# A change to a kernel

A Trainium2 kernel in Tile. Each change is traced through the code before it is run; then its result is given, and at the end why.

## The inputs

From the reference program:

~~~python
D_MODEL = 1024
BATCH = 1
SEQ = 1024
DEPTH = 1
MIX_WIDTH = D_MODEL
GLA_WIDTH = MIX_WIDTH // 2
CONV_WIDTH = MIX_WIDTH - GLA_WIDTH
GLA_HEADS = 4
GLA_DV = GLA_WIDTH // GLA_HEADS
GLA_DK = GLA_DV // 2
GLA_KEY_WIDTH = GLA_HEADS * GLA_DK
GATE_RANK = 16
GATE_TAU = 16.0
CHUNK = 64
CONV_GROUPS = 8
CONV_K = 3
D_FF = 2816
EPS = 1e-6
SPLIT_SIZES = (GLA_KEY_WIDTH,
               GLA_KEY_WIDTH,
               GLA_WIDTH,
               GLA_WIDTH,
               GATE_RANK,
               CONV_WIDTH,
               CONV_WIDTH,
               CONV_WIDTH)
SPLIT_POINTS = tuple(int(v) for v in np.cumsum(SPLIT_SIZES)[:-1])
PROJ_WIDTH = int(sum(SPLIT_SIZES))
kernel_name = "hymba_style_gla_shortconv_macaron"
_drawn_inputs = setup_inputs
def setup_inputs(seed: int = 0) -> dict:
    key = jax.random.key(seed)
    ks = jax.random.split(key, 20)
    f32 = jnp.float32
    def nrm(k, shape, fan_in):
        return jax.random.normal(k, shape, f32) * (fan_in ** -0.5)
    def gain(k, shape):
        return 1.0 + 0.02 * jax.random.normal(k, shape, f32)
    return {
        "x": jax.random.normal(ks[0], (BATCH, SEQ, D_MODEL), f32),
        "ffn1_norm": gain(ks[1], (DEPTH, D_MODEL)),
        "ffn1_w_gate": nrm(ks[2], (DEPTH, D_MODEL, D_FF), D_MODEL),
        "ffn1_w_up": nrm(ks[3], (DEPTH, D_MODEL, D_FF), D_MODEL),
        "ffn1_w_down": nrm(ks[4], (DEPTH, D_FF, D_MODEL), D_FF),
        "mix_norm": gain(ks[5], (DEPTH, D_MODEL)),
        "w_in": nrm(ks[6], (DEPTH, D_MODEL, PROJ_WIDTH), D_MODEL),
        "w_a2": nrm(ks[7], (DEPTH, GATE_RANK, GLA_KEY_WIDTH), GATE_RANK),
        "b_a": 0.01 * jax.random.normal(ks[8], (DEPTH, GLA_KEY_WIDTH), f32),
        "gla_out_norm": gain(ks[9], (DEPTH, GLA_DV)),
        "conv_w": nrm(ks[10], (DEPTH, CONV_K, CONV_WIDTH), CONV_K),
        "w_out": nrm(ks[11], (DEPTH, MIX_WIDTH, D_MODEL), MIX_WIDTH),
        "ffn2_norm": gain(ks[12], (DEPTH, D_MODEL)),
        "ffn2_w_gate": nrm(ks[13], (DEPTH, D_MODEL, D_FF), D_MODEL),
        "ffn2_w_up": nrm(ks[14], (DEPTH, D_MODEL, D_FF), D_MODEL),
        "ffn2_w_down": nrm(ks[15], (DEPTH, D_FF, D_MODEL), D_FF),
        "final_norm": gain(ks[16], (D_MODEL,)),
    }
def setup_inputs(seed=0):
    import zlib
    import numpy as np
    out = dict(_drawn_inputs(seed))
    spreads = {}
    factors = {'ffn1_norm': 4.558,
     'b_a': 23.446,
     'gla_out_norm': 34.388,
     'ffn2_norm': 8.0,
     'final_norm': 8.177}
    for name, (base, spread) in spreads.items():
        noise = np.random.default_rng([zlib.crc32(name.encode()), seed]).standard_normal(out[name].shape)
        drawn = base * np.exp(spread * noise) if base else spread * noise
        out[name] = __import__('jax').numpy.asarray(drawn.astype(out[name].dtype))
    for name, factor in factors.items():
        out[name] = (out[name] * factor).astype(out[name].dtype)
    return out
~~~

## The kernel

This version passes the check below. Parts that the changes do not touch are left out, as marked.

~~~python
from collections import deque
from contextlib import ExitStack
import numpy as np
import concourse.bass as bass
import concourse.tile as tile
from concourse import mybir
from concourse._compat import with_exitstack
F32 = mybir.dt.float32
F32R = mybir.dt.float32r
I32 = mybir.dt.int32
AF = mybir.ActivationFunctionType
ALU = mybir.AluOpType
P = 128
D = 1024
T = 1024
KT = D // P
HALF = 512
DFF = 2816
NF = DFF // P
H = 4
DK = 64
LEVELS = (64, 32, 16, 8, 4, 2, 1)
EPS = 1e-6
TAU = 16.0
GRP = {"q": 0, "k": 1, "g": 2, "u": 4, "b": 6, "c": 8}
OPS = {1: ("L11", "R11"), 2: ("L12", "R21"), 3: ("L22", "S4"), 4: ("T4", "R22"),
       5: ("T1", "S1"), 6: ("T2", "S2"), 7: ("T3", "S3")}
UPS = (1, 5, 6, 2, 7, 3, 4)
DOWN = (1, 2, 6, 3, 7, 5, 4)
PASSES = ((0, 0), (0, 1), (1, 0))
@with_exitstack
def trunk(ctx: ExitStack, tc: tile.TileContext, a, out):
    nc = tc.nc
    ctx.enter_context(nc.allow_non_contiguous_dma(reason="small layouts"))
    cp = ctx.enter_context(tc.tile_pool(name="cp", bufs=1))
    wp = ctx.enter_context(tc.tile_pool(name="wp", bufs=1))
    xp = ctx.enter_context(tc.tile_pool(name="xp", bufs=1, side="right"))
    rp = ctx.enter_context(tc.tile_pool(name="rp", bufs=1, side="right"))
    hp = ctx.enter_context(tc.tile_pool(name="hp", bufs=4))
    uid = [0]
    def nm(s):
        uid[0] += 1
        return f"{s}_{uid[0]}"
    BUFS = {"wo": 5, "wr": 4, "wt": 2, "ao": 3, "t2": 14}
    WIDE = {"wo": 1024, "wr": 1024, "ao": 1024, "t2": 512}
    def room(tag, name, dt=F32):
        return (wp if tag in ("wo", "ao") else rp).tile([P, WIDE[tag]], dt, tag=tag, bufs=BUFS[tag], name=nm(name))
    def t2(name):
        return room("t2", name)
    V, G, S = nc.vector, nc.gpsimd, nc.scalar
    def sub(eng, o, x, y):
        eng.tensor_tensor(o, x, y, op=ALU.subtract)
    def add(eng, o, x, y):
        eng.tensor_tensor(o, x, y, op=ALU.add)
    def split(src, hi, lo, eng=None):
        S.copy(hi, src)
        sub(eng or V, lo, src, hi.bitcast(F32))
    def operand(tag, name, src, eng=None):
        t = room(tag, name, F32R)
        split(src, t[:, 0:512], t[:, 512:1024], eng)
        return t
    used = {"wo": 0, "wr": 0, "wt": 0}
    todo, ready = deque(), {}
    def room_for(tag):
        def take():
            if used[tag] >= BUFS[tag]:
                return False
            used[tag] += 1
            return True
        return take
    def always():
        return True
    def pump(n=None):
        while todo and n != 0:
            n = n and n - 1
            tag, step = todo[0]
            if not tag():
                return
            todo.popleft()
            step()
    def free(tag, n=1):
        used[tag] -= n
        assert used[tag] >= 0
    def need(key):
        if key not in ready:
            pump()
        return ready[key]
    def plan(key, src, order):
        st = {}
        where = {"L11": (0, 0), "T1": (0, 0), "L21": (0, 1), "T3": (0, 1), "L22": (1, 0), "L12": (1, 1)}
        left = {0: {"T1", "T3"}, 1: {"L22", "L12"}, "t": {"T4"}}
        def at(name):
            if name in ("T2", "T4"):
                return st["t"]
            i, c = where[name]
            return st[i][:, c * 512:(c + 1) * 512]
        def part(name):
            def go():
                ready[key, name] = operand("wo", "w", at(name))
                for i, s in left.items():
                    if name in s:
                        s.remove(name)
                        if not s:
                            free("wt" if i == "t" else "wr")
            todo.append((room_for("wo"), go))
        def sums(i):
            def go():
                if i == 2:
                    st["t"] = t2("T")
                x, y = {1: ("L21", "L11"), 2: ("L22", "T1"), 3: ("L22", "L21"), 4: ("L12", "T2")}[i]
                sub(V if i in (2, 4) else G, at(f"T{i}"), at(x), at(y))
            todo.append((room_for("wt") if i == 2 else always, go))
        load(st, src)
        part("L11")
        for i in (1, 2, 3):
            sums(i)
        for p in order[1:]:
            part(OPS[p][0])
            if p == 6:
                sums(4)
    def load(st, src):
        def go(i):
            st[i] = room("wr", "raw")
            nc.sync.dma_start(out=st[i], in_=src[i])
        for i in range(2):
            todo.append((room_for("wr"), lambda i=i: go(i)))
    def plan_plain(key, src, order, home=None, when=None):
        st = {}
        def part(n, name, i, c):
            def go():
                x = st[i][:, c * 512:(c + 1) * 512]
                if home:
                    if n == 0:
                        st["home"] = home()
                    t = st["home"][:, n, :]
                    split(x, t[:, 0:512], t[:, 512:1024])
                    ready[key, name] = t
                else:
                    ready[key, name] = operand("wo", "w", x)
                if name in ("L22", "L12" if order[1] == "L21" else "L21"):
                    free("wr")
            todo.append((when or room_for("wo"), go))
        load(st, src)
        where = {"L11": (0, 0), "L12": (1, 1), "L21": (0, 1), "L22": (1, 0)}
        for n, name in enumerate(order):
            part(n, name, *where[name])
    def plan_unit(src):
        st = {}
        key = ("u", units[0])
        units[0] += 1
        def load():
            st[0] = room("wr", "raw")
            nc.sync.dma_start(out=st[0], in_=src)
        def high():
            st[1] = room("wo", "whi", F32R)
            S.copy(st[1], st[0])
        def low():
            lo = room("wo", "wlo", F32R)
            sub(V, lo, st[0], st[1].bitcast(F32))
            free("wr")
            ready[key] = (st[1], lo)
        todo.extend([(room_for("wr"), load), (room_for("wo"), high), (room_for("wo"), low)])
    units, taken = [0], [0]
    def take():
        u = need(("u", taken[0]))
        taken[0] += 1
        return u
    def retire():
        free("wo", 2)
    clock, later = [0.0], []
    def spawn(gen, wait=0.0):
        later.append([clock[0] + wait, gen])
    def tick(us):
        pump()
        clock[0] += us
        for e in list(later):
            if e[0] <= clock[0]:
                w = next(e[1], None)
                if w is None:
                    later.remove(e)
                else:
                    e[0] = clock[0] + w
    def finish():
        while later:
            tick(100.0)
    nhalf = cp.tile([P, 4], F32, name="nhalf")
    V.memset(nhalf, -0.5)
    warm = cp.tile([P, 1], F32, name="warm")
    S.activation(warm, nhalf[:, 0:1], AF.Silu)
    ones = cp.tile([P, P], F32, name="ones")
    V.memset(ones, 1.0)
    ident = cp.tile([P, P], F32, name="ident")
    gains = cp.tile([P, 4, KT], F32, name="gains")
    w_a1 = cp.tile([P, KT, 16], F32, name="w_a1")
    xs = [xp.tile([P, T], F32, tag=f"x{k}", name=f"x{k}") for k in range(KT)]
    def xh(k, n):
        return xs[k][:, n * HALF:(n + 1) * HALF]
    tiny = ctx.enter_context(tc.tile_pool(name="tiny", bufs=2))
    ctx.enter_context(tc.tile_pool(name="pad", bufs=1)).tile([P, 16], F32, name="pad")
    def rstd_of(ss, n):
        ms = tiny.tile([P, 4], F32, tag="ms", name=nm("ms"))
        G.tensor_scalar_add(ms[:, :n], ss[:, :n], EPS)
        r = tiny.tile([P, 4], F32, tag="rs", name=nm("rs"))
        G.tensor_tensor(r[:, :n], ms[:, :n], nhalf[:, :n], op=ALU.pow)
        return r
    class Norm:
        def __init__(self, c, w=HALF, chain=None):
            self.c, self.w, self.n, self.chain, self.sums = c, w, w // P, chain, []
        def x(self, k):
            return xs[k][:, self.c:self.c + self.w]
        def square(self, k):
            q = t2("sq")[:, :self.w]
            S.activation(q, self.x(k), AF.Square, scale=D ** -0.5)
            return q
        def add(self, k):
            q, sums = self.square(k), self.sums
            if k < 1 + (self.chain is None):
                sums.append(q)
            elif self.chain:
                add(self.chain, sums[0], sums[0], q)
            else:
                i = k % 2 if k < 6 else 0
                add((V, G)[i], sums[i], sums[i], q)
                if k == 6:
                    add(V, sums[0], sums[0], sums.pop())
        def stat(self, st, q, start, stop):
            for j in range(self.n):
                nc.tensor.matmul(st[j], q[:, j * P:(j + 1) * P], ones[:, 0:2], start=start, stop=stop)
        def fin(self, bank, keep=True, waits=(2.7, 1.3), fill=lambda: None):
            n = self.n
            st = bank("st")
            self.stat([st[:, 2 * j:2 * j + 2] for j in range(n)], self.sums[0], True, True)
            ss = tiny.tile([P, 8], F32, tag="st", name=nm("ss"))
            fill()
            V.tensor_scalar_add(ss[:, 0:2 * n], st[:, 0:2 * n], EPS)
            r = tiny.tile([P, 4], F32, tag="rs", name=nm("rs"))
            G.tensor_tensor(r[:, :n], ss.rearrange("p (j c) -> p j c", c=2)[:, :n, 0], nhalf[:, :n], op=ALU.pow)
            fill()
            yield waits[0]
            dg = t2("dg")[:, :self.w]
            V.tensor_tensor(dg.rearrange("p (j c) -> p j c", j=n), ident.unsqueeze(1).to_broadcast([P, n, P]),
                            r[:, :n].unsqueeze(2).to_broadcast([P, n, P]), op=ALU.mult)
            yield waits[1]
            rp = bank("rb")[:, :self.w]
            nc.tensor.matmul(rp, ones, dg, start=True, stop=True)
            self.r = rp
            if keep:
                self.r = t2("rb")[:, :self.w]
                S.copy(self.r, rp)
            fill()
        def raw(self, o, g, k):
            V.scalar_tensor_tensor(o, self.x(k), gains[:, g, k:k + 1], self.r, op0=ALU.mult, op1=ALU.mult)
    def product(ps, lt, r, start):
        n, last = 0, 3 * len(r) - 1
        for k, rk in enumerate(r):
            for i, j in PASSES:
                c = 512 * i + k * P
                nc.tensor.matmul(ps, lt[:, c:c + P], rk[j], start=(start and n == 0), stop=(n == last),
                                 skip_group_check=True)
                n += 1
    def part_of(lt, j):
        return lt[:, j * P:(j + 1) * P], lt[:, 512 + j * P:512 + (j + 1) * P]
    class Ffn:
        def __init__(self, i, g):
            self.i, self.g = i, g
            self.raws, self.h, self.acts, self.pool, self.start = {}, {}, {}, None, None
        def weights(self):
            w, wd = a[f"ffn{self.i}_w"], a[f"ffn{self.i}_wd"]
            by_k = ("L11", "L21", "L12", "L22")
            plan_plain((self.i, "f", 0), w[0], by_k)
            plan_plain((self.i, "f", 1), w[1], by_k, lambda: self.place("S3", [P, 4, 1024]), lambda: self.pool is not None)
            for f in range(2, NF):
                plan((self.i, "f", f), w[f], UPS)
                if f % 2 == 0:
                    plan((self.i, "d", f // 2 - 1), wd[f // 2 - 1], DOWN)
            plan_plain((self.i, "d", NF // 2 - 1), wd[NF // 2 - 1], ("L11", "L12", "L21", "L22"))
        def left(self, item, p):
            return need(((self.i,) + item, OPS[p][0]))
        def bank(self, i):
            return self.pp.tile([P, 512], F32, tag=f"B{i}", name=nm("ps"))
        def bank_norm(self, s):
            return self.bank({"st": 7, "rb": 6}[s])
        def place(self, s, shape=[P, 2, 4, HALF]):
            if s in ("S2", "S3", "S4"):
                return self.pool.tile(shape, F32R, tag=s, name=nm(s))
            return hp.tile(shape, F32R, tag="h", name=nm(s))
        def right(self, name, s):
            self.h[name] = self.place(s)
        def part(self, s, k, src):
            split(src, self.h[s][:, 0, k, :], self.h[s][:, 1, k, :])
        def half0(self, norm):
            raws, prev = self.raws, None
            for i in range(9):
                q, k = divmod(i, 4)
                if i < 8:
                    if k == 0:
                        self.right(("R11", "R21")[q], "R")
                    if q == 0:
                        if k < 3:
                            t = room("ao", "hraw")
                            raws[0, k], raws[1, k] = t[:, 0:512], t[:, 512:1024]
                        else:
                            raws[0, k], raws[1, k] = t2("hraw"), t2("hraw")
                    norm.raw(raws[q, k], self.g, i)
                if prev:
                    self.part(*prev)
                    yield 1.3
                prev = ("R11", "R21")[q % 2], k, raws.get((q, k))
        def half1(self, norm):
            raws = self.raws
            self.right("R12", "S4")
            self.right("R22", "R")
            r = {}
            for q in range(2):
                for k in range(4):
                    r[q, k] = t2("hraw")
                    norm.raw(r[q, k], self.g, 4 * q + k)
                    self.part(("R12", "R22")[q], k, r[q, k])
                yield 3.0
            self.right("S1", "R")
            self.right("S2", "S2")
            for k in range(4):
                add(V, r[1, k], r[0, k], r[1, k])
                self.part("S1", k, r[1, k])
                sub(V, r[1, k], r[1, k], raws[0, k])
                self.part("S2", k, r[1, k])
                sub(G, raws[0, k], raws[0, k], r[0, k])
                sub(G, raws[1, k], raws[1, k], r[1, k])
                yield 3.0
        def half1_end(self):
            for q in range(2):
                self.right(("S3", "S4")[q], ("S3", "S4")[q])
                for k in range(4):
                    self.part(("S3", "S4")[q], k, self.raws[q, k])
                    if k % 2:
                        yield 2.7
            self.raws.clear()
        def r_of(self, s):
            t = self.h[s]
            return [(t[:, 0, k, :], t[:, 1, k, :]) for k in range(4)]
        def plain(self):
            for n in range(2):
                for f in range(2):
                    pss = [self.bank(4 * n + 2 * f + m) for m in range(2)]
                    for q in range(2):
                        lts = [need(((self.i, "f", f), f"L{m + 1}{q + 1}")) for m in range(2)]
                        for k, rk in enumerate(self.r_of(f"R{q + 1}{n + 1}")):
                            for m in range(2):
                                for t, (i, j) in enumerate(PASSES):
                                    c = 512 * i + k * P
                                    nc.tensor.matmul(pss[m], lts[m][:, c:c + P], rk[j],
                                                     start=(q == 0 and k == 0 and t == 0),
                                                     stop=(q == 1 and k == 3 and t == 2))
                            if k < 3:
                                tick(1.36)
                        if q:
                            sg = t2("sg")
                            S.activation(sg, pss[0], AF.Silu)
                            V.tensor_tensor(sg, sg, pss[1], op=ALU.mult)
                            self.acts[f] = self.acts.get(f, ()) + (sg,)
                        if n and f == 0:
                            free("wo", 2)
                        tick(1.36)
        def ups(self, f, pre=None):
            b = 4 * (f % 2)
            st = {"a": b, "b": b + 1, "c": b + 2, "e": b + 3}
            def bk(s):
                st[s] = self.bank(st[s])
                return st[s]
            for p in UPS:
                lt, r = self.left(("f", f), p), self.r_of(OPS[p][1])
                if p == 1:
                    product(bk("a"), lt, r, True)
                    S.copy(bk("b"), st["a"])
                elif p == 5:
                    product(bk("e"), lt, r, True)
                    p5 = t2("p5")
                    S.copy(p5, st["e"])
                elif p == 6:
                    product(st["b"], lt, r, False)
                    S.copy(bk("c"), st["b"])
                elif p == 2:
                    product(st["a"], lt, r, False)
                    u0 = t2("act")
                    S.activation(u0, st["a"], AF.Silu)
                elif p == 7:
                    product(st["c"], lt, r, False)
                    u1 = t2("act")
                    add(V, u1, st["c"], p5)
                elif p == 3:
                    product(st["b"], lt, r, False)
                    add(V, st["b"], st["b"], p5)
                    V.tensor_tensor(u0, u0, st["b"], op=ALU.mult)
                else:
                    product(st["c"], lt, r, False)
                    g1 = t2("sg")
                    S.activation(g1, st["c"], AF.Silu)
                    V.tensor_tensor(u1, u1, g1, op=ALU.mult)
                free("wo")
                tick(2.72)
                if pre and p in (6, 7):
                    next(pre, None)
            self.acts[f] = (u0, u1)
        def xadd(self, d, n, ps):
            V.scalar_tensor_tensor(xh(d, n), ps, 0.5, xh(d, n), op0=ALU.mult, op1=ALU.add)
        def pre(self, g):
            (r11, r12), (r21, r22) = self.acts.pop(2 * g), self.acts.pop(2 * g + 1)
            s1, s2 = t2("S1"), t2("S2")
            def op(x):
                return lambda: operand("ao", "act", x)
            self.rights = rs = []
            rs += [op(r11)(), op(r21)()]
            yield
            add(V, s1, r12, r22)
            sub(V, s2, s1, r11)
            sub(G, r21, r21, s2)
            sub(G, r12, r11, r12)
            rs += [op(s2)(), op(r21), op(r12), op(s1), op(r22)]
            yield
        def down(self, g):
            a0, b0 = [0, 3, 1, 2], [4, 7, 5, 6]
            av, bv = {}, {}
            for n, p in enumerate(DOWN):
                lt, rt = self.left(("d", g), p), self.rights[n]
                r = [(rt[:, 0:512], rt[:, 512:1024])]
                for j in range(4):
                    l4 = part_of(lt, j)
                    if p == 1:
                        av[j] = self.bank(a0[j])
                        self.prod1(av[j], l4, r, True)
                        bv[j] = self.bank(b0[j])
                        S.copy(bv[j], av[j])
                    elif p == 2:
                        self.prod1(av[j], l4, r, False)
                        self.xadd(j, 0, av[j])
                    elif p == 6:
                        self.prod1(bv[j], l4, r, False)
                        av[j] = self.bank(a0[j])
                        S.copy(av[j], bv[j])
                    elif p == 3:
                        self.prod1(bv[j], l4, r, False)
                        self.xadd(4 + j, 0, bv[j])
                    elif p == 7:
                        self.prod1(av[j], l4, r, False)
                        self.xadd(4 + j, 1, av[j])
                    elif p == 5:
                        bv[j] = self.bank(b0[j])
                        self.prod1(bv[j], l4, r, True)
                        t = t2("dx")
                        S.mul(t, bv[j], 0.5)
                        for i in range(2):
                            add(G, xh(4 + j, i), xh(4 + j, i), t)
                    else:
                        self.prod1(av[j], l4, r, False)
                        self.xadd(j, 1, av[j])
                if n + 3 < len(DOWN):
                    self.rights[n + 3] = self.rights[n + 3]()
                free("wo")
                tick(2.72)
        def prod1(self, ps, l2, r, start):
            for n, (i, j) in enumerate(PASSES):
                nc.tensor.matmul(ps, l2[i], r[0][j], start=(start and n == 0), stop=(n == 2), skip_group_check=True)
        def down_last(self, after, ranges):
            g = NF // 2 - 1
            (r11, r12), (r21, r22) = self.acts.pop(2 * g), self.acts.pop(2 * g + 1)
            key = ((self.i,) + ("d", g))
            m = 0
            rts = [[operand("ao", "act", x) for x in (r11, r21)], [operand("ao", "act", r12), None]]
            for n, (c, w) in enumerate(ranges):
                h, o = divmod(c, HALF)
                for d in range(KT):
                    if n == 1 and d == 0:
                        rts[1][1] = operand("ao", "act", r22)
                    ps = self.bank((0, 1, 2, 3, 4, 5)[m % 6])[:, :w]
                    m += 1
                    for q in range(2):
                        lt = need((key, f"L{1 + d // 4}{1 + q}"))
                        l2 = part_of(lt, d % 4)
                        for k, (i, j) in enumerate(PASSES):
                            nc.tensor.matmul(ps, l2[i], rts[h][q][:, 512 * j + o:512 * j + o + w],
                                             start=(q == 0 and k == 0), stop=(q == 1 and k == 2))
                    xv = xs[d][:, c:c + w]
                    V.scalar_tensor_tensor(xv, ps, 0.5, xv, op0=ALU.mult, op1=ALU.add)
                    after(n, d)
                    if n == len(ranges) - 1 and d % 4 == 3:
                        free("wo", 2)
                    tick(1.36 * w / HALF)
        def run(self, after, shut, ranges):
            since = here()
            self.plain()
            for _ in self.side:
                pass
            spawn(self.half1_end())
            if self.start:
                behind(self.start)
            for f in range(2, NF):
                g = f // 2 - 1
                if f % 2:
                    self.ups(f)
                else:
                    self.ups(f, self.pre(g))
                    self.down(g)
            shut()
            in_order(since, nc.tensor)
            self.end = here()
            self.down_last(after, ranges)
    def mixer_plans():
        def group(name, i=0):
            for kh in range(2):
                plan_unit(a["w_fm"][GRP[name] + i, kh])
        def conv(i):
            for name in "cub":
                group(name, i)
# ... lines 514 to 530 left out
    class Mixer:
        def __init__(self, es):
            pool = lambda n, b, **k: es.enter_context(tc.tile_pool(name=n, bufs=b, reuse_waits="tile", **k))
            self.gp, self.sp = pool("gp", 9), pool("sp", 2)
            self.pp = pool("pp", 8, space=bass.MemoryType.PSUM)
            cp = pool("mc", 1)
            for name, shape, dt in (("masks", [P, len(LEVELS), 64], I32), ("ind", [P, 2], F32), ("b_a", [P, 2], F32),
                                    ("gla_out_norm", [P, 1], F32), ("conv_w", [P, 4, 3], F32), ("w_a2", [32, 256], F32)):
                t = cp.tile(shape, dt, name=name)
                setattr(self, name, t)
                if name != "w_a2":
                    nc.sync.dma_start(out=t, in_=a[name])
                else:
                    for i in range(2):
                        nc.sync.dma_start(out=t[16 * i:16 * i + 16, :], in_=a[name])
            self.state = cp.tile([P, 2, 256], F32, name="state")
            self.carry = cp.tile([P, 4, 2], F32, name="carry")
            G.memset(self.state, 0.0)
        def bank(self, s):
            return self.pp.tile([P, 512], F32, tag="ps", name=nm(s))
        def gl(self, s, dt=F32):
            return self.gp.tile([P, 1024], dt, tag="g", name=nm(s))
        def small(self, shape, tag):
            return self.sp.tile(shape, F32, tag=tag, name=nm(tag))
# ... lines 555 to 596 left out
        def project_fm(self, name, h):
            dst = self.gl(name)
            def done(f, ps):
                S.mul(dst[:, f * 512:(f + 1) * 512], ps, DK ** -0.5 if name == "q" else 1.0)
            self.proj(h, done)
            return dst
# ... lines 603 to 617 left out
        def project_g(self, sg, h):
            for i in range(2):
                s = self.gl("g")
                def done(f, ps):
                    S.activation(s[:, f * 512:(f + 1) * 512], ps, AF.Silu)
                self.proj(h, done)
                sg.append(s)
        def short_conv(self, z, i, h, n):
            cu = []
            def gate(f, ps):
                t = self.small([P, 514], "cu")
                S.copy(t[:, 2:514], ps)
                cu.append(t)
            def value(f, ps):
                ft, t = 2 * i + f, cu[f]
                V.tensor_tensor(t[:, 2:514], ps, t[:, 2:514], op=ALU.mult)
# ... lines 634 to 640 left out
                for j in (1, 0):
                    V.scalar_tensor_tensor(zv, t[:, j:j + 512], self.conv_w[:, ft, j:j + 1], zv,
                                           op0=ALU.mult, op1=ALU.add)
            def out(f, ps):
                zv = z[:, f * 512:(f + 1) * 512]
                V.tensor_tensor(zv, ps, zv, op=ALU.mult)
            for done in (gate, value, out):
                self.proj(h, done)
        def in_h(self, name):
            t = hp.tile([P, 4, 1024], F32R, tag="h", name=nm(name))
            return [t[:, i, :] for i in range(2)], [t[:, 2 + i, :] for i in range(2)]
        def gla_scores(self, at, q, k, b):
# ... lines 653 to 658 left out
            for li, s in enumerate(LEVELS + (None,)):
# ... lines 660 to 668 left out
                    def blk(t):
                        return t.rearrange("p (n s) -> p n s", s=2 * s)
# ... lines 671 to 682 left out
                if s is not None:
                    V.tensor_tensor(zb[:, :, 0:s], zb[:, :, 0:s], blk(k)[:, :, 0:s], op=ALU.mult)
                    for hh in range(2):
                        pr = slice(DK * hh, DK * hh + DK)
                        def second(t):
                            return t[pr].rearrange("p (m n s) -> p m n s", m=8, s=2 * s)[:, :, :, s:]
                        dst = zq[pr].rearrange("p (m h n s) -> p m h n s", m=8, h=2, s=s)[:, :, hh]
# ... lines 690 to 769 left out
        def gla_gate(self, os_, sg, c):
            pt = self.bank("ot")
            for h in range(H):
                o = (c % 2) * 512 + h * P
                nc.tensor.transpose(pt[:, h * P:(h + 1) * P], os_[c // 2][:, o:o + P], ident)
            for i in range(2):
                sv = sg[i].rearrange("p (h c) -> p h c", h=2)[:, :, c * P:(c + 1) * P]
                V.scalar_tensor_tensor(sv, pt[:, i * 256:(i + 1) * 256].rearrange("p (h c) -> p h c", h=2),
                                               self.gla_out_norm[:, 0:1], sv, op0=ALU.mult, op1=ALU.mult)
# ... lines 779 to 795 left out
        def conv_parts(self, r):
            yield 5.0
            hi, lo = self.in_h("z")
            for i in range(2):
                split(r["z"][i], hi[i], lo[i])
                if i == 0:
                    yield 5.0
            r["zact"] = hi, lo
        def mix(self, n, h, front):
            r = {x: [] for x in ("at", "prep", "v", "z", "g", "o")}
            def conv(i):
                r["z"].append(room("ao", "z"))
                self.short_conv(r["z"][i], i, h, n)
# ... lines 809 to 821 left out
            return r
        def out_proj(self, n, act, after=None):
            for dh in range(2):
                pss = [self.bank("dn") for _ in range(4)]
# ... lines 826 to 840 left out
    def norm_h(norm, h, bank, keep=True):
        yield from norm.fin(bank, keep)
        hi, lo = (hp.tile([P, KT, HALF], F32R, tag="h", name=nm("h")) for _ in range(2))
        h += [hi, lo]
        prev = None
        for k in range(KT + 1):
            if k < KT:
                raw = t2("hraw")
                norm.raw(raw, 1, k)
            if prev is not None:
                split(prev, hi[:, k - 1, :], lo[:, k - 1, :])
                yield 1.3
            prev = raw
    def in_order(since, *engines):
        prev, es = {}, [e.engine for e in engines]
        for i in nc.cur_bb.bb.instructions[since:]:
            if i.engine not in es:
                continue
            if i.engine in prev:
                tc.add_manual_dep(i, prev[i.engine], mybir.DependencyInfo(
                    mybir.DependencyClass.NoSync, mybir.DependencyReason.DATA), reason="order")
            prev[i.engine] = i.name
        return here(), prev
    def here():
        return len(nc.cur_bb.bb.instructions)
    def behind(start):
        since, prev = start
        for i in nc.cur_bb.bb.instructions[since:]:
            if i.engine in (V.engine, S.engine, G.engine) and i.engine in prev:
                tc.add_manual_dep(i, prev[i.engine], mybir.DependencyInfo(
                    mybir.DependencyClass.NoSync, mybir.DependencyReason.DATA), reason="order")
    psum = lambda es, n: es.enter_context(tc.tile_pool(name=n, bufs=1, space=bass.MemoryType.PSUM, reuse_waits="tile"))
    side = lambda es, n: es.enter_context(tc.tile_pool(name=n, bufs=1, reuse_waits="tile"))
    f1, f2 = Ffn(1, 0), Ffn(2, 2)
    n1 = [Norm(0, chain=V), Norm(HALF, chain=G)]
    n2 = [Norm(0), Norm(HALF, chain=G)]
    n3 = [Norm(0), Norm(HALF)]
    tail = [(0, HALF), (HALF, 256), (HALF + 256, 256)]
    n4 = [Norm(*tail[0]), Norm(*tail[1]), Norm(*tail[2], chain=V)]
    halves = [(0, HALF), (HALF, HALF)]
    f1.weights()
    mixer_plans()
    f2.weights()
    eh, ep = ExitStack(), ExitStack()
    f1.pool = side(eh, "h1")
    f1.pp = psum(ep, "p1")
    for k in range(KT):
        nc.sync.dma_start(out=xh(k, 0), in_=a["x"][k * P:(k + 1) * P, 0:HALF])
    nc.sync.dma_start(out=gains, in_=a["gains"])
    nc.sync.dma_start(out=ident, in_=a["ident"])
    pump(2)
    for k in range(KT):
        n1[0].add(k)
    begin = n1[0].fin(f1.bank_norm, False)
    next(begin)
    pump(2)
    next(begin)
    next(begin, None)
    pump(4)
    for k in range(KT):
        nc.sync.dma_start(out=xh(k, 1), in_=a["x"][k * P:(k + 1) * P, HALF:T])
    nc.sync.dma_start(out=w_a1, in_=a["w_a1"])
    for k, _ in enumerate(f1.half0(n1[0])):
        if k >= 4:
            pump(1)
        n1[1].add(k)
    f1.start = in_order(0, nc.tensor, V, S, G)
    def second(f, norm, wait):
        yield wait
        yield from norm.fin(f.bank_norm)
        yield from f.half1(norm)
    f1.side = second(f1, n1[1], 8.0)
    spawn(f1.side)
    pump()
    hm = [[], []]
    def to_mix(n, d):
        n2[n].add(d)
        if n == 0 and d == KT - 1:
            spawn(norm_h(n2[0], hm[0], f1.bank_norm, False), 4.0)
    f1.run(to_mix, eh.close, halves)
    finish()
    in_order(f1.end, nc.tensor, V, S, G)
    ep.close()
    em = ExitStack()
    m = Mixer(em)
    spawn(norm_h(n2[1], hm[1], m.bank), 3.0)
    m0 = m.mix(0, hm[0], False)
    m0["room"] = lambda: m.in_h("o")
    spawn(m.conv_parts(m0))
    m1 = m.mix(1, hm[1], True)
    m1["room"] = lambda: ([m.gl("o", F32R) for _ in range(2)], [m.gl("o", F32R) for _ in range(2)])
    spawn(m.conv_parts(m1))
    to_ffn2 = lambda n, d: n3[n].add(d)
    m.out_proj(0, m0["zact"])
    m.out_proj(0, m0["act"], to_ffn2)
    def begin_ffn2():
        yield 2.0
        yield from n3[0].fin(m.bank)
        yield from f2.half0(n3[0])
    spawn(begin_ffn2())
    m.out_proj(1, m1["zact"])
    assert "act" in m1
    m.out_proj(1, m1["act"], to_ffn2)
    finish()
    em.close()
    f2.pool = side(eh, "h2")
    f2.pp = psum(ep, "p2")
    f2.side = second(f2, n3[1], 0.0)
    spawn(f2.side)
    def store(n, k, y):
        c, w = tail[n]
        eng = (nc.sync, nc.scalar)[k // 2 % 2]
        eng.dma_start(out=out[k * P:(k + 2) * P, c:c + w].rearrange("(i p) c -> p i c", p=P), in_=y)
    def scaled(n, k):
        c, w = tail[n]
        y = room("wr", "y")[:, :2 * w].rearrange("p (i c) -> p i c", i=2)
        for i in range(2):
            n4[n].raw(y[:, i, :], 3, k + i)
            if i == 0:
                yield
        store(n, k, y)
        yield
    def first():
        yield from n4[0].fin(f2.bank_norm)
        for k in range(0, KT, 2):
            y = room("wr", "y")
            for i in range(2):
                xg, yv = t2("xg"), y[:, i * HALF:(i + 1) * HALF]
                S.mul(xg, n4[0].x(k + i), gains[:, 3, k + i:k + i + 1])
                G.tensor_tensor(yv, xg, n4[0].r, op=ALU.mult)
            store(0, k, y.rearrange("p (i c) -> p i c", i=2))
            yield 1.3
    def second_range():
        yield from n4[1].fin(f2.bank_norm, False, (2.0, 1.3))
# ... lines 975 to 985 left out
            def fill():
                for y in ys[:2]:
                    next(y)
                del ys[:2]
# ... lines 990 to 999 left out
def _constants():
    j = np.arange(P)[:, None]
    masks = np.zeros((P, len(LEVELS), 64), np.int32)
    for li, s in enumerate(LEVELS):
        i = (np.arange(64) // s) * 2 * s
        masks[:, li, :] = (j >= i[None]) & (j < i[None] + s)
    ind = np.zeros((P, 2), np.float32)
    ind[:DK, 0] = 1
    ind[DK:, 1] = 1
    return {"ident": np.eye(P, dtype=np.float32), "masks": masks, "ind": ind}
def _cut(w, kper, cols):
    n = w.shape[1] // cols
    return w.reshape(KT // kper, kper, P, n, cols).transpose(3, 0, 2, 1, 4).reshape(n, KT // kper, P, kper * cols)
def _up_blocks(gate, up):
    g, u = (w.reshape(2, 4, P, NF, P).transpose(0, 3, 2, 1, 4).reshape(2, NF, P, 512) for w in (gate, up))
    return np.stack([np.concatenate([g[0], u[0]], axis=2), np.concatenate([u[1], g[1]], axis=2)], axis=1)
def _down_blocks(wd):
    w = wd.reshape(NF // 2, 2, P, D)
    return np.stack([w[:, 0], np.concatenate([w[:, 1, :, 512:], w[:, 1, :, :512]], axis=2)], axis=1)
def kernel(**inputs):
# ... lines 1020 to 1024 left out
    gains = np.stack([i[g].reshape(KT, P) for g in ("ffn1_norm", "mix_norm", "ffn2_norm", "final_norm")])
# ... lines 1026 to 1043 left out
    aps = {k: nc.dram_tensor(f"in_{k}", v.shape, mybir.dt.from_np(v.dtype), kind="ExternalInput").ap()
           for k, v in arr.items()}
    out = nc.dram_tensor("out_0", (D, T), F32, kind="ExternalOutput").ap()
# ... lines 1047 to 1051 left out
~~~

## The check

Each version is built for the chip and then run in the instruction-level simulator with its race detector on. The run must end, and the outputs must be finite and agree with the reference within bounds. A version can fail by a data race, a semaphore race, a deadlock, NaN or inf, wrong values, a read of memory that it has not written, or a refusal by the build. The simulator fills memory that was never written with NaN and refuses most reads of bytes that still belong to an earlier tile. Tile gives a tile its slot at its first write; tiles of one tag take their slots in the order in which the code first writes them, while other ready work may be reordered; a deadlock over slots is found when the kernel is built.

## Change 1, to the kernel above

~~~diff
--- before.py
+++ after.py
@@ -118,13 +118,13 @@
             part(OPS[p][0])
             if p == 6:
                 sums(4)
-    def load(st, src):
+    def load(st, src, queue=nc.sync):
         def go(i):
             st[i] = room("wr", "raw")
-            nc.sync.dma_start(out=st[i], in_=src[i])
+            queue.dma_start(out=st[i], in_=src[i])
         for i in range(2):
             todo.append((room_for("wr"), lambda i=i: go(i)))
-    def plan_plain(key, src, order, home=None, when=None):
+    def plan_plain(key, src, order, home=None, when=None, queue=nc.sync):
         st = {}
         def part(n, name, i, c):
             def go():
@@ -140,7 +140,7 @@
                 if name in ("L22", "L12" if order[1] == "L21" else "L21"):
                     free("wr")
             todo.append((when or room_for("wo"), go))
-        load(st, src)
+        load(st, src, queue)
         where = {"L11": (0, 0), "L12": (1, 1), "L21": (0, 1), "L22": (1, 0)}
         for n, name in enumerate(order):
             part(n, name, *where[name])
@@ -186,7 +186,6 @@
     nhalf = cp.tile([P, 4], F32, name="nhalf")
     V.memset(nhalf, -0.5)
     warm = cp.tile([P, 1], F32, name="warm")
-    S.activation(warm, nhalf[:, 0:1], AF.Silu)
     ones = cp.tile([P, P], F32, name="ones")
     V.memset(ones, 1.0)
     ident = cp.tile([P, P], F32, name="ident")
@@ -206,14 +205,21 @@
     class Norm:
         def __init__(self, c, w=HALF, chain=None):
             self.c, self.w, self.n, self.chain, self.sums = c, w, w // P, chain, []
+            self.homes, self.late = {}, []
+        def room(self, s):
+            return self.homes[s] if s in self.homes else t2(s)[:, :self.w]
         def x(self, k):
             return xs[k][:, self.c:self.c + self.w]
         def square(self, k):
-            q = t2("sq")[:, :self.w]
+            q = self.room(f"sq{k}" if self.homes else "sq")
             S.activation(q, self.x(k), AF.Square, scale=D ** -0.5)
             return q
         def add(self, k):
-            q, sums = self.square(k), self.sums
+            self.late.append((k, self.square(k)))
+            if k:
+                self.sum()
+        def sum(self):
+            (k, q), sums = self.late.pop(0), self.sums
             if k < 1 + (self.chain is None):
                 sums.append(q)
             elif self.chain:
@@ -228,6 +234,8 @@
                 nc.tensor.matmul(st[j], q[:, j * P:(j + 1) * P], ones[:, 0:2], start=start, stop=stop)
         def fin(self, bank, keep=True, waits=(2.7, 1.3), fill=lambda: None):
             n = self.n
+            while self.late:
+                self.sum()
             st = bank("st")
             self.stat([st[:, 2 * j:2 * j + 2] for j in range(n)], self.sums[0], True, True)
             ss = tiny.tile([P, 8], F32, tag="st", name=nm("ss"))
@@ -237,7 +245,7 @@
             G.tensor_tensor(r[:, :n], ss.rearrange("p (j c) -> p j c", c=2)[:, :n, 0], nhalf[:, :n], op=ALU.pow)
             fill()
             yield waits[0]
-            dg = t2("dg")[:, :self.w]
+            dg = self.room("dg")
             V.tensor_tensor(dg.rearrange("p (j c) -> p j c", j=n), ident.unsqueeze(1).to_broadcast([P, n, P]),
                             r[:, :n].unsqueeze(2).to_broadcast([P, n, P]), op=ALU.mult)
             yield waits[1]
@@ -245,7 +253,7 @@
             nc.tensor.matmul(rp, ones, dg, start=True, stop=True)
             self.r = rp
             if keep:
-                self.r = t2("rb")[:, :self.w]
+                self.r = self.room("rb")
                 S.copy(self.r, rp)
             fill()
         def raw(self, o, g, k):
@@ -263,13 +271,19 @@
     class Ffn:
         def __init__(self, i, g):
             self.i, self.g = i, g
-            self.raws, self.h, self.acts, self.pool, self.start = {}, {}, {}, None, None
+            self.raws, self.h, self.acts, self.pool, self.norms = {}, {}, {}, None, None
         def weights(self):
             w, wd = a[f"ffn{self.i}_w"], a[f"ffn{self.i}_wd"]
             by_k = ("L11", "L21", "L12", "L22")
-            plan_plain((self.i, "f", 0), w[0], by_k)
+            plan_plain((self.i, "f", 0), w[0], by_k, queue=nc.scalar if self.i == 1 else nc.sync)
             plan_plain((self.i, "f", 1), w[1], by_k, lambda: self.place("S3", [P, 4, 1024]), lambda: self.pool is not None)
-            for f in range(2, NF):
+            first = 2
+            if self.i == 1:
+                first = 4
+                plan_plain((self.i, "f", 2), w[2], by_k, lambda: hp.tile([P, 4, 1024], F32R, tag="h", name=nm("L")), always)
+                plan((self.i, "f", 3), w[3], UPS)
+                plan((self.i, "d", 0), wd[0], DOWN)
+            for f in range(first, NF):
                 plan((self.i, "f", f), w[f], UPS)
                 if f % 2 == 0:
                     plan((self.i, "d", f // 2 - 1), wd[f // 2 - 1], DOWN)
@@ -361,6 +375,157 @@
                         if n and f == 0:
                             free("wo", 2)
                         tick(1.36)
+        def block(self, f, n, rights):
+            pss = [self.bank(b) for b in (((0, 1), (2, 3), (4, 5)), ((6, 7), (0, 1), (5, 6)))[n][f]]
+            for q in range(2):
+                lts = [need(((self.i, "f", f), f"L{m + 1}{q + 1}")) for m in range(2)]
+                for k, rk in enumerate(self.r_of(rights[q])):
+                    for m in range(2):
+                        for t, (i, j) in enumerate(PASSES):
+                            c = 512 * i + k * P
+                            nc.tensor.matmul(pss[m], lts[m][:, c:c + P], rk[j],
+                                             start=(q == 0 and k == 0 and t == 0),
+                                             stop=(q == 1 and k == 3 and t == 2))
+                    if n and f == 0 and k == 3:
+                        free("wo", 2)
+                    yield pss
+        def opening(self, n0, n1, load1):
+            h, raws, r = self.h, {}, {}
+            X, R1 = ("X11", "X21"), ("R12", "R22")
+            h["X11"], h["X21"] = self.place("S2"), self.place("S4")
+            for norm in (n0, n1):
+                t = hp.tile([P, 2, 4, HALF], F32, tag="h", name=nm("sq"))
+                norm.homes.update({f"sq{k}": t[:, k // 4, k % 4, :] for k in range(KT)})
+            def some(b, n):
+                for _ in range(n):
+                    ps = next(b)
+                return ps
+            def xpart(k):
+                t, g = h[X[k // 4]], gains[:, self.g, k:k + 1]
+                S.mul(t[:, 0, k % 4, :], xh(k, 0), g)
+                V.scalar_tensor_tensor(t[:, 1, k % 4, :], xh(k, 0), g, t[:, 0, k % 4, :].bitcast(F32),
+                                       op0=ALU.mult, op1=ALU.subtract)
+            def gated(pss, n):
+                o = t2("act")
+                if n == 0:
+                    V.tensor_tensor(o, pss[0], n0.r, op=ALU.mult)
+                    V.tensor_tensor(pss[1], pss[1], n0.r, op=ALU.mult)
+                S.activation(o, o if n == 0 else pss[0], AF.Silu)
+                yield
+                V.tensor_tensor(o, o, pss[1], op=ALU.mult)
+                yield o
+            def chain(*steps):
+                for k in range(4 + len(steps) - 1):
+                    for i, step in enumerate(steps):
+                        if 0 <= k - i < 4:
+                            step(k - i)
+            def parts(s, src, make=None):
+                t = h[s]
+                def first(k):
+                    if make:
+                        make(k)
+                    S.copy(t[:, 0, k, :], src(k))
+                def second(k):
+                    sub(V, t[:, 1, k, :], src(k), t[:, 0, k, :].bitcast(F32))
+                chain(first, second)
+            w = self.bank(7)
+            for i in range(14):
+                nc.tensor.matmul(w[:, 0:P], ones, ones, start=True, stop=True)
+            pump(1)
+            xpart(0)
+            pump(1)
+            for k in range(1, KT):
+                xpart(k)
+                if k in (2, 3):
+                    pump(1)
+            pump(2)
+            load1()
+            a0 = self.block(0, 0, X)
+            ps00 = some(a0, 8)
+            pump(2)
+            a1 = self.block(1, 0, X)
+            some(a1, 2)
+            for k in range(KT):
+                n0.add(k)
+                if k == 5:
+                    pump(2)
+            some(a1, 1)
+            fin = n0.fin(self.bank_norm)
+            for k in range(3):
+                n1.add(k)
+            next(fin)
+            some(a1, 2)
+            n1.add(3)
+            next(fin)
+            n1.add(4)
+            some(a1, 1)
+            next(fin, None)
+            for k in range(5, KT):
+                n1.add(k)
+            pump(6)
+            act00 = gated(ps00, 0)
+            next(act00)
+            ps10 = some(a1, 2)
+            fin = n1.fin(self.bank_norm)
+            next(fin)
+            act10 = gated(ps10, 0)
+            a = [next(act00)]
+            b = self.block(2, 0, X)
+            some(b, 2)
+            next(act10)
+            next(fin)
+            a.append(next(act10))
+            some(b, 1)
+            next(fin, None)
+            ps20 = some(b, 5)
+            self.right("R11", "R")
+            for q in range(2):
+                t = room("ao", "hraw")
+                raws[0, 2 * q], raws[0, 2 * q + 1] = t[:, 0:512], t[:, 512:1024]
+            parts("R11", lambda k: raws[0, k], lambda k: n0.raw(raws[0, k], self.g, k))
+            for q in range(2):
+                self.right(R1[q], "R")
+                for k in range(4):
+                    r[q, k] = t2("hraw")
+                if q:
+                    act20 = gated(ps20, 0)
+                    next(act20)
+                parts(R1[q], lambda k: r[q, k], lambda k: n1.raw(r[q, k], self.g, 4 * q + k))
+                if q:
+                    a.append(next(act20))
+            ps01 = some(self.block(0, 1, R1), 8)
+            h["S3"], h["R21"] = h["X21"], h["X11"]
+            parts("S3", lambda k: r[0, k], lambda k: sub(V, r[0, k], raws[0, k], r[0, k]))
+            act = gated(ps01, 1)
+            next(act)
+            for k in range(4):
+                sub(V, r[1, k], r[1, k], r[0, k])
+            c = [next(act)]
+            ps11 = some(self.block(1, 1, R1), 8)
+            t = room("ao", "hraw")
+            raws[1, 0], raws[1, 1], raws[1, 2], raws[1, 3] = t[:, 0:512], t[:, 512:1024], t2("hraw"), t2("hraw")
+            parts("R21", lambda k: raws[1, k], lambda k: n0.raw(raws[1, k], self.g, 4 + k))
+            for k in range(4):
+                sub(V, raws[1, k], raws[1, k], r[1, k])
+            self.right("S1", "S3")
+            act = gated(ps11, 1)
+            next(act)
+            parts("S1", lambda k: raws[0, k], lambda k: add(V, raws[0, k], raws[0, k], r[1, k]))
+            c.append(next(act))
+            self.acts[0], self.acts[1] = (a[0], c[0]), (a[1], c[1])
+            pump(4)
+            ps21 = some(self.block(2, 1, R1), 8)
+            act = gated(ps21, 1)
+            next(act)
+            self.acts[2] = (a[2], next(act))
+            def rest():
+                self.right("S2", "R")
+                parts("S2", lambda k: r[1, k])
+                yield 2.7
+                self.right("S4", "R")
+                parts("S4", lambda k: raws[1, k])
+                yield
+            spawn(rest())
         def ups(self, f, pre=None):
             b = 4 * (f % 2)
             st = {"a": b, "b": b + 1, "c": b + 2, "e": b + 3}
@@ -487,13 +652,18 @@
                     tick(1.36 * w / HALF)
         def run(self, after, shut, ranges):
             since = here()
-            self.plain()
-            for _ in self.side:
-                pass
-            spawn(self.half1_end())
-            if self.start:
-                behind(self.start)
-            for f in range(2, NF):
+            if self.norms:
+                self.opening(*self.norms)
+                self.ups(3, self.pre(0))
+                start = in_order(0, nc.tensor, V, S, G)
+                self.down(0)
+                behind(start)
+            else:
+                self.plain()
+                for _ in self.side:
+                    pass
+                spawn(self.half1_end())
+            for f in range(4 if self.norms else 2, NF):
                 g = f // 2 - 1
                 if f % 2:
                     self.ups(f)
@@ -872,7 +1042,7 @@
     psum = lambda es, n: es.enter_context(tc.tile_pool(name=n, bufs=1, space=bass.MemoryType.PSUM, reuse_waits="tile"))
     side = lambda es, n: es.enter_context(tc.tile_pool(name=n, bufs=1, reuse_waits="tile"))
     f1, f2 = Ffn(1, 0), Ffn(2, 2)
-    n1 = [Norm(0, chain=V), Norm(HALF, chain=G)]
+    n1 = [Norm(0, chain=V), Norm(HALF, chain=V)]
     n2 = [Norm(0), Norm(HALF, chain=G)]
     n3 = [Norm(0), Norm(HALF)]
     tail = [(0, HALF), (HALF, 256), (HALF + 256, 256)]
@@ -884,34 +1054,22 @@
     eh, ep = ExitStack(), ExitStack()
     f1.pool = side(eh, "h1")
     f1.pp = psum(ep, "p1")
-    for k in range(KT):
-        nc.sync.dma_start(out=xh(k, 0), in_=a["x"][k * P:(k + 1) * P, 0:HALF])
-    nc.sync.dma_start(out=gains, in_=a["gains"])
-    nc.sync.dma_start(out=ident, in_=a["ident"])
+    def load_x(n):
+        for k in range(KT):
+            nc.sync.dma_start(out=xh(k, n), in_=a["x"][k * P:(k + 1) * P, n * HALF:(n + 1) * HALF])
+    def load1():
+        nc.sync.dma_start(out=ident, in_=a["ident"])
+        load_x(1)
+        nc.sync.dma_start(out=w_a1, in_=a["w_a1"])
+    nc.scalar.dma_start(out=gains, in_=a["gains"])
     pump(2)
-    for k in range(KT):
-        n1[0].add(k)
-    begin = n1[0].fin(f1.bank_norm, False)
-    next(begin)
-    pump(2)
-    next(begin)
-    next(begin, None)
-    pump(4)
-    for k in range(KT):
-        nc.sync.dma_start(out=xh(k, 1), in_=a["x"][k * P:(k + 1) * P, HALF:T])
-    nc.sync.dma_start(out=w_a1, in_=a["w_a1"])
-    for k, _ in enumerate(f1.half0(n1[0])):
-        if k >= 4:
-            pump(1)
-        n1[1].add(k)
-    f1.start = in_order(0, nc.tensor, V, S, G)
+    load_x(0)
+    S.activation(warm, nhalf[:, 0:1], AF.Silu)
+    f1.norms = (*n1, load1)
     def second(f, norm, wait):
         yield wait
         yield from norm.fin(f.bank_norm)
         yield from f.half1(norm)
-    f1.side = second(f1, n1[1], 8.0)
-    spawn(f1.side)
-    pump()
     hm = [[], []]
     def to_mix(n, d):
         n2[n].add(d)
~~~

### Trace

1. The hunks in order.
- `load` and `plan_plain` take a `queue`. FFN1's block 0 loads on `nc.scalar` into tag `wr`.
- The `warm` activation moves later.
- `Norm` gains `homes` and `late`, so sums lag squares by one tile. `dg` and `rb` go through `self.room`.
- `weights` plans f=2 of FFN1 as a plain block in an `h` tile, then f=3, then d=0.
- `block` and `opening` are new: banks B0 to B7, tags `h`, `S2`, `S3`, `S4`, `t2`, `ao`.
- `run` branches on `norms`, and the strict ordering now ends after `ups(3)`.
- `n1[1]` chains on V. The setup becomes `load_x` and `load1`.

2. Do the weights exist when the blocks ask for them? The queue is f0: 2 loads and 4 parts; f1 and f2 the same; then f3. `pump(2)` before `run` issues f0's loads. The single pumps (one before `xpart(0)`, one after, then k=2 and k=3) make L11, L21, L12, L22. `pump(2)` loads f1. After `a0`, `pump(2)` makes f1's L11 and L21, which q=0 of `a1` needs. `if k == 5: pump(2)` makes L12 and L22. The fifth `next` of `a1`, where q=1 begins, comes after 2+1+2 calls, later than that. `pump(6)` does all of f2 before `b`. Yields: a1 is 2+1+2+1+2 = 8 and b is 2+1+5 = 8, so both complete.

3. Counters for `wr` and `wo`. f0 holds 2 `wr`; L12 and L22 free one each. f1 then takes 2 and frees 2, and f2 repeats that. f0 holds 4 of 5 `wo` until `if n and f == 0 and k == 3: free("wo", 2)`, which runs for q=0 and q=1 of `block(0, 1, R1)`: 4 freed. f1 and f2 live in homes and take no `wo`. `pump(4)` then starts f3 with `wo` at 0. The counts balance.

4. Slots of tag `h`, four in all. First writes go sq(n0), sq(n1), L of f2, R11: four. R12 is fifth. Is one free by then? sq(n0) has its last reader in `self.stat(...)` inside n0's `fin`, emitted long before. R22 takes sq(n1)'s slot after n1's `fin`. Live then: L, R11, R12, R22. `rest` adds S2 and S4 with place "R". That would be six, but L and R12 have their last reads in `ps21`, emitted before `spawn(rest())`; `OPS` names no R12. Live in `ups`: R11, R22, S2, S4. Four fit.

5. Tags S2, S3, S4. X11 sits in S2, X21 in S4, f1's L in S3. `h["S3"], h["R21"] = h["X21"], h["X11"]` rewrites both tiles in place; their last readers are in `block(2, 0, X)`, earlier in the code, and Tile tracks write after read on the same tile. S1 asks for a new S3 tile after `ps11`, f1's last use. These are ordered.

6. Tag `t2`, 14 slots. Long-lived tiles by the R22 step: rb0, rb1, act00, act10, eight `r` and act20, making 13; both `dg` tiles are dead. Then rb1 dies (12) and c0 comes (13). After `sub(V, r[1, k], r[1, k], r[0, k])` the four `r[0]` die: 9. The two `raws[1]` give 11, rb0 dies (10), c1 and c2 give 12. The first tick of `ups(3)` pumps f3's `T`: 13. `rest` then emits S2 and frees four before `p5`. The peak is 13, so the strict engine order always finds a slot.

7. Tag `ao`, three slots. `raws[0]` takes two, `raws[1]` one. `pre(0)` first runs at p=6 and takes two; `raws[0]` ended with S1 in `opening`. The third is wanted at p=7, so S4 must be out. Clock: first tick 2.72 emits S2, due again at 5.42; second tick is 5.44, and S4 is emitted. S2 also exists before p=6, and S4 before p=3. The margin is 0.02 but fixed arithmetic decides it.

8. PSUM banks. The warm matmuls use B7, which is never read; `st` then takes B7, `rb` B6, again for n1. Blocks at n=0 take (0,1), (2,3), (4,5). n=1 takes (6,7) after both `fin` calls, (0,1) after act00's last multiply, (5,6) after act20's and c0's. `ups(3)` takes 4 to 7, all consumed by then. The two open groups of a block are in separate banks, so no `first_mm` clears the other's bits, matching the PSUM page of the Trainium skill.

9. Operand legality. `V.tensor_tensor(pss[1], pss[1], n0.r, ...)` has one PSUM input, since `keep` copied `n0.r` to SBUF, and writes fp32. The skill's PSUM page allows only one PSUM tensor input to VectorE; this keeps to it. No `G` instruction touches PSUM. X tiles are F32R, written as such by `S.mul` and `V`.

10. Arithmetic. Blocks at n=0 multiply the weights by x·g, then scale by r per column, which commutes with the contraction. S3 = R11−R12. Then r[1] = R22−S3 = R12+R22−R11, equal to the old S2. S1 = R11+r[1] = R12+R22, and S4 = R21−S2. All equal the old ones. R21's parts are read before the subtraction. `acts` 0 to 2 hold (n=0, n=1) pairs; `pre(0)` pops 0 and 1 during `ups(3)`, and `pre(1)` finds 2 and 3.

11. The lagged sums. k=0 queues; k=1 to 7 each sum the previous tile; `fin` flushes the eighth through `while self.late`. With no chain, `sums.pop()` still happens at k=6 and k=7 adds to `sums[0]`. One more `sq` stays live in the n2, n3 and n4 phases. `last` and `out_proj` are partly left out; the printed lines show no exhaustion.

12. Ordering. `in_order(0, ...)` covers emissions through `ups(3)`, and steps 3 to 8 show that emission order itself is feasible. The later `in_order(since, nc.tensor)` repeats TensorE edges already recorded: the same predecessor, so no cycle. How the builder treats a repeated edge is not shown. New names: `load1`, the local `a` and `c` shadow nothing that the nested functions need. `gains` arrives by the scalar queue ahead of `xpart`, with the dependency tracked by Tile; `ident` and x half 1 come in `load1` before `dg` and `n1.add`.

13. Weighing. No fault was followed to failure. The riskiest new access is the reuse of `h` slots by S2 and S4 while R11 and R22 live, closed by `ps21 = some(self.block(2, 1, R1), 8)` preceding `spawn(rest())`. The `t2` peak of 13 of 14 is next, with a slot deadlock as the remaining risk. The forecast is a pass.

Verdict before the run: it passes the check (chance of passing: 81 in 100).

### Result

The version passed the check.

## Why change 1 passed

A near version deadlocked:

~~~text
DeadlockException: Deadlock detected!
Tile raw_121_953 (needed by I-954, InstDMACopy from kernel.py::124) is waiting for a slot of tag 'wr' of pool 'rp' (bufs=4); all of that tag's slots are held by raw_63_612, raw_64_614, raw_92_778, raw_93_780.
Tile S1_66_633 (needed by I-693, InstTensorTensor from kernel.py::54) is waiting for a slot of tag 't2' of pool 'rp' (bufs=14); all of that tag's slots are held by act_28_328, act_34_369, act_51_453, act_54_532, act_62_610, act_72_691, hraw_47_449, hraw_48_450, hraw_49_451, hraw_50_452, hraw_57_589, hraw_58_590, hraw_59_591, hraw_60_592.
[cut]
~~~

From that version to this one:

~~~diff
--- before.py
+++ after.py
@@ -280,6 +280,7 @@
             first = 2
             if self.i == 1:
-                first = 3
+                first = 4
                 plan_plain((self.i, "f", 2), w[2], by_k, lambda: hp.tile([P, 4, 1024], F32R, tag="h", name=nm("L")), always)
+                plan((self.i, "f", 3), w[3], UPS)
                 plan((self.i, "d", 0), wd[0], DOWN)
             for f in range(first, NF):
@@ -502,6 +503,6 @@
             c = [next(act)]
             ps11 = some(self.block(1, 1, R1), 8)
-            for k in range(4):
-                raws[1, k] = t2("hraw")
+            t = room("ao", "hraw")
+            raws[1, 0], raws[1, 1], raws[1, 2], raws[1, 3] = t[:, 0:512], t[:, 512:1024], t2("hraw"), t2("hraw")
             parts("R21", lambda k: raws[1, k], lambda k: n0.raw(raws[1, k], self.g, 4 + k))
             for k in range(4):
@@ -510,14 +511,11 @@
             act = gated(ps11, 1)
             next(act)
-            pump(4)
             parts("S1", lambda k: raws[0, k], lambda k: add(V, raws[0, k], raws[0, k], r[1, k]))
             c.append(next(act))
             self.acts[0], self.acts[1] = (a[0], c[0]), (a[1], c[1])
-            pre = self.pre(0)
-            next(pre)
+            pump(4)
             ps21 = some(self.block(2, 1, R1), 8)
             act = gated(ps21, 1)
             next(act)
-            next(pre)
             self.acts[2] = (a[2], next(act))
             def rest():
@@ -529,5 +527,4 @@
                 yield
             spawn(rest())
-            return in_order(0, nc.tensor, V, S, G)
         def ups(self, f, pre=None):
             b = 4 * (f % 2)
@@ -657,5 +654,7 @@
             since = here()
             if self.norms:
-                start = self.opening(*self.norms)
+                self.opening(*self.norms)
+                self.ups(3, self.pre(0))
+                start = in_order(0, nc.tensor, V, S, G)
                 self.down(0)
                 behind(start)
@@ -665,5 +664,5 @@
                     pass
                 spawn(self.half1_end())
-            for f in range(3 if self.norms else 2, NF):
+            for f in range(4 if self.norms else 2, NF):
                 g = f // 2 - 1
                 if f % 2:
~~~

The riskiest place is tag `t2`, 14 slots, under an engine order fixed through `ups(3)`. At the end of `opening` six activations, four `r[1]` and two of `raws[1]` are live: 12. The first tick of `ups(3)` pumps `T`, making 13. `rest` then emits S2 in that tick, which frees the four `r[1]`, before `p5` and well before `s1`.

The near version put all four `raws[1]` in `t2` and called `next(pre)` twice inside `opening`. Its message lists that load: six `act`, `hraw_47` to `hraw_50` (likely `r[1]`) and `hraw_57` to `hraw_60` (likely `raws[1]`), 14 in all, with `S1_66_633` wanting a fifteenth. The S2 and S4 parts that would free them come from `spawn(rest())`, emitted later. `return in_order(...)` pinned the `S1` add, and `behind(start)` kept later work behind it. The `wr` wait is likely a consequence.

Two lines keep this right: `t = room("ao", "hraw")`, which moves two of `raws[1]` out of `t2`, and `self.ups(3, self.pre(0))`, which delays `S1` until S2 and S4 are out. The `ao` slot lent there is freed by S4 before `op(s2)()` needs it. Under the pinned order, Tile's rule that a slot is held until its tile's last use decides the case; it shows in the message.

On a chip. No chip run of this version is shown, and a pass in the simulator leaves that open.

The trace in hindsight. The forecast was right; steps 6 and 7 decided it.

Step 6 holds: its list by the R22 step, act20 included, is 13 tiles, and the later counts recount to 12 and 13.

Step 7's clock is right, but its "margin is 0.02" makes the case look tighter than it is: if S4 missed the tick at 5.44, the next at 8.16, after p=6, would still emit it before p=7.

Step 2, "comes after 2+1+2 calls", is off: the fifth `next` is the last of those five.

Steps 11 and 12 left exhaustion in unprinted code and repeated TensorE edges open; the pass settles both for the build. The remaining "slot deadlock" doubt is settled too.

To carry over. When a change pins engine order over code that shares slot-limited tags, count the live tiles of each tag at every new first write, and check that the readers which free a slot are emitted before the write that needs it.
